# A change to a kernel

A Trainium2 kernel in Tile for eight cores. Each change is traced through the code before it is run; then its result is given, and at the end why.

## The inputs

From the reference program:

~~~python
D_MODEL = 1024
BATCH = 1
SEQ = 128
DEPTH = 2
DEC_BATCH = 1
DEC_SEQ = 128
PAST_LEN = 128
GRID_W = 64
N_HEADS = 4
QK_NOPE = 128
QK_ROPE = 64
V_DIM = 128
Q_LORA = 384
KV_LORA = 256
POOL_W = 512
POOL_GROUPS = 4
POOL_WINDOWS = (2, 4, 8, 16)
POOL_CH = POOL_W // POOL_GROUPS
D_MIX = N_HEADS * V_DIM + POOL_W
D_IN = Q_LORA + KV_LORA + QK_ROPE + POOL_W
D_FF = 2816
N_EXPERTS = 8
TOP_K = 2
D_FF_EXPERT = 3584
N_DENSE = (DEPTH + 1) // 2
N_MOE = DEPTH // 2
ROPE_BASE = 10000.0
EPS = 1e-6
Q_BLOCK = 128
kernel_name = "hymba_mla_pool_prefix_dit_step"
_drawn_inputs = setup_float32
def setup_float32(seed: int = 0) -> dict:
    key = jax.random.key(0)
    ks = iter(jax.random.split(key, 32))
    f32 = jnp.float32
    def nrm(shape, fan_in, mult=1.0):
        return jax.random.normal(next(ks), shape, f32) * (mult * fan_in ** -0.5)
    def gain(shape):
        return 1.0 + 0.02 * jax.random.normal(next(ks), shape, f32)
    return {
        "x_prompt": jax.random.normal(next(ks), (BATCH, SEQ, D_MODEL), f32),
        "x_sample": jax.random.normal(next(ks), (DEC_BATCH, DEC_SEQ, D_MODEL), f32),
        "c": jax.random.normal(next(ks), (DEC_BATCH, D_MODEL), f32),
        "cache_ckv": jax.random.normal(next(ks), (DEC_BATCH, DEPTH, PAST_LEN, KV_LORA), f32),
        "cache_kpe": jax.random.normal(next(ks), (DEC_BATCH, DEPTH, PAST_LEN, QK_ROPE), f32),
        "c_ctx": jax.random.normal(next(ks), (D_MODEL,), f32),
        "norm1_g": gain((DEPTH, D_MODEL)),
        "norm2_g": gain((DEPTH, D_MODEL)),
        "w_ada": nrm((DEPTH, D_MODEL, 6 * D_MODEL), D_MODEL, 0.5),
        "b_ada": 0.02 * jax.random.normal(next(ks), (DEPTH, 6 * D_MODEL), f32),
        "w_in": nrm((DEPTH, D_MODEL, D_IN), D_MODEL),
        "q_norm_g": gain((DEPTH, Q_LORA)),
        "kv_norm_g": gain((DEPTH, KV_LORA)),
        "w_uq": nrm((DEPTH, Q_LORA, N_HEADS * (QK_NOPE + QK_ROPE)), Q_LORA),
        "w_ukv": nrm((DEPTH, KV_LORA, N_HEADS * (QK_NOPE + V_DIM)), KV_LORA),
        "w_pool": nrm((DEPTH, POOL_GROUPS, POOL_CH, POOL_CH), POOL_CH),
        "pool_scale": gain((DEPTH, POOL_W)),
        "w_out": nrm((DEPTH, D_MIX, D_MODEL), D_MIX),
        "ffn_w_gate": nrm((N_DENSE, D_MODEL, D_FF), D_MODEL),
        "ffn_w_up": nrm((N_DENSE, D_MODEL, D_FF), D_MODEL),
        "ffn_w_down": nrm((N_DENSE, D_FF, D_MODEL), D_FF),
        "moe_w_router": nrm((N_MOE, D_MODEL, N_EXPERTS), D_MODEL),
        "moe_w_gate": nrm((N_MOE, N_EXPERTS, D_MODEL, D_FF_EXPERT), D_MODEL),
        "moe_w_up": nrm((N_MOE, N_EXPERTS, D_MODEL, D_FF_EXPERT), D_MODEL),
        "moe_w_down": nrm((N_MOE, N_EXPERTS, D_FF_EXPERT, D_MODEL), D_FF_EXPERT),
        "final_norm_g": gain((D_MODEL,)),
    }
def setup_float32(seed=0):
    import zlib
    import numpy as np
    out = dict(_drawn_inputs(seed))
    spreads = {}
    factors = {'cache_kpe': 3.466,
     'norm1_g': 2.874,
     'norm2_g': 3.145,
     'q_norm_g': 7.433,
     'kv_norm_g': 2.89,
     'pool_scale': 5.742,
     'final_norm_g': 2.796}
    for name, (base, spread) in spreads.items():
        noise = np.random.default_rng([zlib.crc32(name.encode()), seed]).standard_normal(out[name].shape)
        drawn = base * np.exp(spread * noise) if base else spread * noise
        out[name] = __import__('jax').numpy.asarray(drawn.astype(out[name].dtype))
    for name, factor in factors.items():
        out[name] = (out[name] * factor).astype(out[name].dtype)
    return out
def setup_inputs():
    return {k: jnp.asarray(v).astype(jnp.bfloat16) for k, v in setup_float32(0).items()}
~~~

## The kernel

This version passes the check below. Parts that the changes do not touch are left out, as marked.

~~~python
from contextlib import ExitStack
import ml_dtypes
import numpy as np
from concourse import mybir, bass
AF = mybir.ActivationFunctionType
ALU = mybir.AluOpType
AX = mybir.AxisListType
ET = mybir.EngineType
BF = mybir.dt.bfloat16
F32 = mybir.dt.float32
G = [list(range(8))]
# ... lines 12 to 18 stand in the diff
(E_SEL, E_OH, E_NEG, E_OWN, E_TB, E_SC, F_END) = (0, 8, 16, 24, 32, 40, 48)
def _table():
    t = np.zeros((8, 128, E_END), np.float32)
    f = np.zeros((8, 128, F_END), np.float32)
    half = 32
    tok = np.arange(128)
    fr = 10000.0 ** (-np.arange(0, half, 2, dtype=np.float32) / half)
    ar = (tok // 64).astype(np.float32)[:, None] * fr
    ac = (tok % 64).astype(np.float32)[:, None] * fr
# ... lines 28 to 34 left out
    for r in range(8):
# ... lines 36 to 48 left out
        f[r, :, E_SEL:E_SEL + 8] = (i[:, None] % 8 == j[None, :])
# ... lines 50 to 76 left out
def kernel(tc, ins, outs):
    nc = tc.nc
    V, S, GP, PE = nc.vector, nc.scalar, nc.gpsimd, nc.tensor
    SYNC = mybir.DependencyInfo(mybir.DependencyClass.Sync, mybir.DependencyReason.DATA)
    FB = [(0, 128), (128, 128), (256, 96)]
    def load(out, in_, limit=None):
# ... lines 83 to 95 left out
        recent.append((b.ins.name, n))
# ... lines 97 to 102 left out
    with ctx:
        P = ctx.enter_context(tc.sbuf_pool(name="p", bufs=1))
        WK = ctx.enter_context(tc.sbuf_pool(name="wk", bufs=2))
        RG = ctx.enter_context(tc.sbuf_pool(name="ring", bufs=NSLOT))
        PG = ctx.enter_context(tc.psum_pool(name="pg", bufs=3))
        p1 = ctx.enter_context(ExitStack())
        PA = p1.enter_context(tc.psum_pool(name="pa", bufs=1))
        PS = p1.enter_context(tc.psum_pool(name="ps", bufs=2))
        ctx.enter_context(tc.manual_schedule(engines={ET.PE, ET.Activation, ET.DVE, ET.Pool, ET.SP}))
        def T(shape, dt, name):
            return P.tile(list(shape), dt, name=name)
        def pg(dt=F32):
            return PG.tile([128, 512 if dt == F32 else 1024], dt, name="g")
        PSp = [PS]
        def ps(dt=F32, w=512):
            return PSp[0].tile([128, w], dt, name="s")
# ... lines 119 to 124 left out
        sV = (pidV >> 2).with_bounds(min_val=0, max_val=1)
# ... lines 126 to 131 left out
        S.dma_start(out=t16[:], in_=t16d[:, :])
# ... lines 133 to 140 left out
        S.dma_start(out=vt1[0:96, :], in_=ins["b_ada"].rearrange("l (k p) -> (l k) p", p=128))
        S.dma_start(out=vt1[96:112, :], in_=ins["norm1_g"].rearrange("l (k p) -> (l k) p", p=128))
        tab = T([128, E_END], F32, "tab")
        fl = T([128, F_END], F32, "fl")
# ... lines 145 to 147 left out
        nc.sync.dma_start(out=fl[:], in_=fld[bass.ds(pidS, 1), :, :].rearrange("a p f -> p (a f)"))
# ... lines 149 to 152 left out
        GP.dma_start(out=vtb[8:14, :], in_=ins["q_norm_g"].rearrange("l (k p) -> (l k) p", p=128))
        GP.dma_start(out=vtb[14:18, :], in_=ins["kv_norm_g"].rearrange("l (k p) -> (l k) p", p=128))
        GP.dma_start(out=vtb[18:20, :], in_=ins["pool_scale"][:, :])
        GP.dma_start(out=vtb[20:36, :], in_=ins["norm2_g"].rearrange("l (k p) -> (l k) p", p=128))
        GP.dma_start(out=vtb[0:8, :], in_=ins["final_norm_g"][:].rearrange("(k p) -> k p", p=128))
        W = [{} for _ in range(2)]
        def load_in(l):
            w = W[l]
# ... lines 161 to 168 left out
        def load_u(l):
            w = W[l]
            src = ins["w_in"][l].rearrange("(k p) c -> p k c", p=128)
            w["u"] = cut(small, 1024 * l, 8, 128)
            load(w["u"], src[:, :, bass.ds(pid4 * 128 + 704, 128)])
        def load_small(l):
            w = W[l]
            w["uq"] = cut(small, 3072 + 576 * l, 3, 192)
            load(w["uq"], ins["w_uq"][l].rearrange("(k p) c -> p k c", p=128))
            w["ukv"] = cut(small, 4224 + 512 * l, 2, 256)
            load(w["ukv"], ins["w_ukv"][l].rearrange("(k p) c -> p k c", p=128))
# ... lines 180 to 185 left out
        def load_out(l):
            w = W[l]
# ... lines 188 to 191 left out
        wfd = cut(slots[3], 0, 3, 1024)
        wr = T([128, 8], BF, "wr")
        load_in(0)
        def moe_pieces():
            for ci in range(NCH):
                t = slot()
                wg, wu, wd = cut(t, 0, 8, 256), cut(t, 2048, 8, 256), cut(t, 4096, 2, 1024)
                chunks.append((wg, wu, wd))
                f0 = ci * 256
                for d_, nm in ((wg, "moe_w_gate"), (wu, "moe_w_up")):
                    src = ins[nm][0, 0].rearrange("(k p) f -> p k f", p=128)
                    for h_ in range(2):
                        yield d_[:, 4 * h_:4 * h_ + 4, :], src[:, 4 * h_:4 * h_ + 4, f0:f0 + 256]
                src = ins["moe_w_down"][0, 0, f0:f0 + 256].rearrange("(k p) c -> p k c", p=128)
                for h_ in range(2):
                    yield wd[:, h_:h_ + 1, :], src[:, h_:h_ + 1, :]
        chunks = []
        pieces = moe_pieces()
        def moe_load(n, limit=None):
            for _ in range(n):
                nxt = next(pieces, None)
                if nxt is None:
                    return
                load(nxt[0], nxt[1], limit)
        def win1():
            load_small(0)
            load_u(0)
            nc.sync.dma_start(out=tab[:], in_=tabd[bass.ds(pidS, 1), :, :].rearrange("a p f -> p (a f)"))
            for h_ in range(2):
                load(wadaB0[:, 4 * h_:4 * h_ + 4], adas[0][:, 4 * h_:4 * h_ + 4, bass.ds(pidS * 512 + 2048, 512)])
            for h_ in range(4):
                load(wada1[:, 2 * h_:2 * h_ + 2], adas[1][:, 2 * h_:2 * h_ + 2, bass.ds(pidS * 768, 768)])
# ... lines 224 to 227 left out
                load(wfg[:, 4 * h_:4 * h_ + 4], fgs[:, 4 * h_:4 * h_ + 4])
            for h_ in range(4):
                load(wfu[:, 2 * h_:2 * h_ + 2], fus[:, 2 * h_:2 * h_ + 2], TRICKLE)
        def win2():
# ... lines 232 to 254 stand in the diff
        kc = T([128, 8], F32, "kc")
        for i, v_ in enumerate([1024 * EPS, 384 * EPS, 256 * EPS, 0.5 * float(np.log(2.0)), float(np.log(16.0)), 0.0]):
            V.memset(kc[:, i:i + 1], v_)
        K1024, K384, K256, KL2, KL16, K0 = [kc[:, i:i + 1] for i in range(6)]
        wsrc = T([128, 512], BF, "wsrc")
        V.memset(wsrc[:], 0.5)
        ones = T([128, 128], BF, "ones")
# ... lines 262 to 269 stand in the diff
        sgs = [T([128, C], BF, f"sg{i}") for i in range(2)]
# ... lines 271 to 278 stand in the diff
        CS = tab[:, E_CS:E_CS + 128]
        def warm(n):
            for i in range(n):
                PE.matmul(WPS[:], lhsT=wsrc[:, 0:128], rhs=wsrc[:], start=True, stop=True)
        lnt = [0]
        def rpow(dst, src, bias, e, post=K0):
            n = dst.shape[0]
            tmp = WK.tile([128, 256], F32, name="lntmp")
            t_ = tmp[0:n, 0:dst.shape[1]]
            S.activation(t_, src, AF.Ln, bias=bias[0:n])
            S.activation(dst, t_, AF.Exp, bias=post[0:n], scale=e)
        def ag(dst, src, pat, kind="repeat"):
            with tc.collective(replica_groups=G, shared_outs=list(dst), sems=len(dst)) as cc:
                incs = []
                for d, s_, p_, sem in zip(dst, src, pat, cc.sems):
                    kw = {"rearrange": p_} if p_.startswith("A2A") is True else {"repeat": p_}
                    if p_.startswith("A2A"):
                        kw = {"rearrange": p_[4:]}
                    incs.append(cc.remote_dma_broadcast_einops(d, s_, remote_sem=sem, **kw))
                for d, i_, sem in zip(dst, incs, cc.sems):
                    cc.wait_inc(sem, i_, acquire=[d])
        AGP = "R p f -> S p R f"
        ROWS = "R p f -> S (R p) f"
        A2A = "A2A R p S f -> S p R f"
        mod = [T([128, 48, 2], F32, f"mod{l}") for l in range(2)]
        S.preload_act_table_set("silu_and_others")
        warm(4)
        cond = T([128, 2, 8], BF, "cond")
        tp = ps(BF)
        PE.transpose(tp[:, 0:16], vta[:], ident[0:16, 0:16])
        S.activation(cond[:], tp[:, 0:16], AF.Silu)
        S.preload_act_table_set("natural_log_exp_and_others")
        warm(4)
        v1T = T([128, 112], F32, "v1T")
        tp = ps(BF)
        PE.transpose(tp[:, 0:112], vt1[:], ident[0:112, 0:112])
        V.tensor_copy(v1T[:], tp[:, 0:112])
        def ada_pe(w, nb):
            p = ps()
# ... lines 318 to 324 left out
        def add_bias(l, raw, b0, n):
            return V.tensor_tensor(mod[l][:, b0:b0 + n, :], raw.rearrange("p r (b c) -> p (r b) c", c=2),
                            v1T[:, 48 * l + b0:48 * l + b0 + n].unsqueeze(2).to_broadcast([128, n, 2]), ALU.add)
        stA = T([128, 4], F32, "stA")
        rvA = T([128, 8, 4], F32, "rvA")
        ada_mm(wadaA0, 2, stA[:])
        ag([rvA[:]], [stA[:]], [AGP])
        idA = T([128, 2, 128], BF, "idA")
# ... lines 333 to 339 stand in the diff
                    PE.matmul((ACB if h_ else ACA)[:, (k % 4) * 128:(k % 4 + 1) * 128], lhsT=xin[:, s, k * 128:(k + 1) * 128], rhs=idA[:, s, :],
                              start=(s == 0), stop=(s == 1))
            hv = (ACB if h_ else ACA)[:].rearrange("p (a b) -> p a b", a=4)
            b = V.tensor_copy(xT[:, 4 * h_:4 * h_ + 4, :], hv)
            S.activation(sqx[:, 4 * h_:4 * h_ + 4, :], hv, AF.Square)
        window(b, win1)
        xown = T([128, 2, 128], BF, "xown")
        V.tensor_copy(xown[:], xin[:, :, bass.ds(pidV * 128, 128)])
        nps = ps()
        for k in range(8):
            PE.matmul(nps[:, 0:128], lhsT=ones[:], rhs=sqx[:, k, :], start=(k == 0), stop=(k == 7))
        Rb0 = T([128, 128], BF, "Rb0")
        rpow(Rb0[:], nps[:, 0:128], K1024, -0.5)
        tp = ps(BF)
        for s in range(2):
            PE.transpose(tp[:, s * 128:(s + 1) * 128], xown[:, s, :], ident)
        xres = T([128, 2, 128], F32, "xA")
        V.tensor_copy(xres[:], tp[:, 0:256])
        xn = T([128, 8, 128], BF, "o1")
        V.tensor_tensor(xn[:], xT[:], Rb0[:].unsqueeze(1).to_broadcast([128, 8, 128]), ALU.mult)
        vbT = T([128, 36], F32, "vbT")
        tp = ps(BF)
        PE.transpose(tp[:, 0:36], vtb[:], ident[0:36, 0:36])
        V.tensor_copy(vbT[:], tp[:, 0:36])
# ... lines 364 to 372 left out
        V.tensor_scalar(mrow[0:1, 128:256], ones[0:1, :], fl[0:1, E_SC + 4:E_SC + 5], None, ALU.mult)
        si = T([128, C], BF, "si")
        GP.memset(si[:], 0.0)
        GP.memset(si[32:33, :], 1.0)
        def perm(dst, src):
            d = dst.rearrange("p k (a b c) -> p k a b c", a=2, b=2)
            s_ = src.rearrange("p k (a b c) -> p k a b c", a=2, b=2)
            for a in range(2):
                V.tensor_copy(d[:, :, a, 0, :], s_[:, :, a, 1, :])
# ... lines 382 to 400 stand in the diff
            for j in range(2):
                PE.transpose(tp[:, j * 128:(j + 1) * 128], w["cckv"][:, j * 128:(j + 1) * 128], ident)
            PE.transpose(tp[:, 256:384], w["ckpe"][:].rearrange("p a b -> p (a b)"), ident)
            V.tensor_copy(cT[:], tp[:, 0:256])
            V.tensor_copy(kk[:, 128:256], tp[:, 256:384])
            p = ps()
            for j in range(2):
                PE.matmul(p[:, 0:128], lhsT=w["ukv"][:, j, 0:128], rhs=cT[:, j, :], start=(j == 0), stop=(j == 1))
            for j in range(2):
                PE.matmul(p[:, 128:256], lhsT=cT[:, j, :], rhs=w["ukv"][:, j, 128:256], start=(j == 0), stop=(j == 1))
            V.tensor_copy(kT[:, 128:256], p[:, 0:128])
            V.tensor_copy(v[:, 1, :], p[:, 128:256])
# ... lines 413 to 419 stand in the diff
        prep_kr(0)
        warm(5)
        add_bias(0, rvA[:], 0, 16)
        def scale32(l, g, b0, name):
            t = T([128, 8, 2], F32, name)
            V.scalar_tensor_tensor(t[:], mod[l][:, b0:b0 + 8, :], 1.0, g.unsqueeze(2).to_broadcast([128, 8, 2]), ALU.add, ALU.mult)
# ... lines 426 to 428 left out
        V.tensor_scalar(gs1o[:], gs1[:, :, bass.ds(sV, 1)].rearrange("p k a -> p (k a)"), 32.0, None, ALU.mult)
        sh1o = T([128, 8], F32, "sh1o")
        V.tensor_copy(sh1o[:], mod[0][:, 0:8, bass.ds(sV, 1)].rearrange("p k a -> p (k a)"))
        H0 = T([128, 8, 128], BF, "H")
# ... lines 433 to 437 left out
        def mixer(l, H, st, early, mid, mid2, wait_work):
            w = W[l]
            q2t = pg()
            PR = {"kr": ACA[:, 0:128], 3: ACA[:, 128:256], 4: ACA[:, 256:384],
                  0: ACB[:, 0:128], 1: ACB[:, 128:256], 2: q2t[:, 0:128]}
            def shift(b):
                c0 = 640 if b == "kr" else b * 128
                PE.matmul(PR[b], lhsT=st["brow"][0:1, c0:c0 + 128], rhs=st["rinv"], start=False, stop=True)
            def proj(b):
                o = PR[b]
                for k in range(8):
                    lw = w["kr"][:, k, :] if b == "kr" else w["in"][:, k, b * 128:(b + 1) * 128]
                    PE.matmul(o, lhsT=lw, rhs=H[:, k, :], start=(k == 0), stop=(k == 7 and st is None))
                if st is not None:
# ... lines 452 to 455 left out
            kv = ACA[:, 128:384].rearrange("p (a b) -> p a b", a=2)
            q01 = ACB[:, 0:256].rearrange("p (a b) -> p a b", a=2)
            if st is None:
                proj(3)
                proj(4)
                proj("kr")
            else:
                for i, b in enumerate((3, 4, "kr")):
                    for k in range(8):
                        lw = w["kr"][:, k, :] if b == "kr" else w["in"][:, k, b * 128:(b + 1) * 128]
                        PE.matmul(PR[b], lhsT=lw, rhs=H[:, k, :], start=(i == 0 and k == 0), stop=False, skip_group_check=True)
                    if i == 0:
                        st.update(st["make"]())
                for b in (3, 4, "kr"):
                    c0 = 640 if b == "kr" else b * 128
                    PE.matmul(PR[b], lhsT=st["brow"][0:1, c0:c0 + 128], rhs=st["rinv"], start=False, stop=True, skip_group_check=True)
            V.tensor_copy(cT[:, 3:5, :], kv)
            S.activation(sq[:, 3:5, :], kv, AF.Square)
            V.tensor_tensor(ks[:], PR["kr"], CS if st is None else st["CSR"], ALU.mult)
# ... lines 475 to 481 left out
            sp_ = ps()
            for k in range(2):
                PE.matmul(sp_[:, 0:128], lhsT=ones[:], rhs=sq[:, 3 + k, :], start=(k == 0), stop=(k == 1 and st is None))
            if st is not None:
                PE.matmul(sp_[:, 0:128], lhsT=ones[0:1, :], rhs=st["eprow"], start=False, stop=True)
            rkv = T([128, 128], F32, "m_rkv")
            rpow(rkv[:], sp_[:, 0:128], K256 if st is None else K0, -0.5, KL16)
            kp = pg()
            for k in range(2):
                PE.matmul(kp[:, 0:128], lhsT=w["ukvs"][:, k, 0:128], rhs=cT[:, 3 + k, :], start=(k == 0), stop=(k == 1))
            for k in range(2):
                PE.matmul(kp[:, 128:256], lhsT=cT[:, 3 + k, :], rhs=w["ukvs"][:, k, 128:256], start=(k == 0), stop=(k == 1))
# ... lines 494 to 497 left out
            V.tensor_tensor(w["kT"][:, 0:128], kp[:, 0:128], rkv[:], ALU.mult)
            u_ = pg()
            for k in range(8):
                PE.matmul(u_[:, 0:128], lhsT=H[:, k, :], rhs=w["u"][:, k, :], start=(k == 0), stop=(k == 7))
            u = T([128, 128], BF, "m_u")
            qp = pg()
            for b in range(2):
                for k in range(3):
                    PE.matmul(qp[:, b * 128:(b + 1) * 128], lhsT=w["uqs"][:, k, b * 128:(b + 1) * 128],
                              rhs=cT[:, k, :], start=(k == 0), stop=(k == 2))
            S.copy(w["kk"][:, 0:128], kp[:, 256:384])
            qr = T([128, 128], BF, "m_qr")
            qn = T([128, 128], BF, "m_qn")
            S.copy(qn[:], qp[:, 0:128])
            V.tensor_tensor(qr[:], qp[:, 128:256], CS, ALU.mult)
            if st is None:
                V.tensor_copy(u[:], u_[:, 0:128])
            else:
                V.tensor_scalar(u[:], u_[:, 0:128], st["rtok"], None, ALU.mult)
# ... lines 517 to 521 left out
            rpow(rs[:], sp_[:, 128:130], K384 if st is None else st["lnb"], -0.5, KL2)
            sc = pg()
            PE.matmul(sc[:, 0:256], lhsT=ones[0:1, :], rhs=mrow[:], start=True, stop=False)
            PE.matmul(sc[:, 0:256], lhsT=qn[:], rhs=w["kT"][:], start=False, stop=False)
            PE.matmul(sc[:, 0:256], lhsT=qr[:], rhs=w["kk"][:], start=False, stop=True)
            u2 = ps()
# ... lines 528 to 537 left out
            S.activation(w["v"][:, 0, :], kp[:, 128:256], AF.Copy, scale=rs[:, 1:2])
            S.activation(mix[:, 1, :], u2[:, 128:256], AF.Copy, scale=psc[l])
# ... lines 540 to 545 left out
            pt = ps(BF)
            for j in range(2):
                PE.transpose(pt[:, j * 128:(j + 1) * 128], pn[:, j * 128:(j + 1) * 128], ident)
            pT = T([128, 256], BF, "m_pT")
            V.tensor_copy(pT[:], pt[:, 0:256])
            op = pg()
# ... lines 552 to 558 stand in the diff
                V.scalar_tensor_tensor(cn[:, k, :], rkv[:], kg[l][:, k:k + 1], cT[:, 3 + k, :], ALU.mult, ALU.mult)
            tp = ps(BF)
            for k in range(2):
                PE.transpose(tp[:, k * 128:(k + 1) * 128], cn[:, k, :], ident)
            PE.transpose(tp[:, 256:320], w["kk"][0:64, 0:128], ident[0:64, 0:64])
            oc = T([128, 320], BF, f"oc{l}")
            V.tensor_copy(oc[:], tp[:, 0:320])
            w["oc"] = oc
            wait_work()
            ma = mixa[:].rearrange("p (s h) (j t) -> p s h j t", s=2, j=2)
            yp = pg()
            yv = yp[:, 0:256].rearrange("p (s t) -> p s t", s=2)
# ... lines 571 to 576 left out
            return yp
# ... lines 578 to 587 left out
        def fold_base(gs, base):
            xg_ = T([128, 2, 128], F32, "xgs")
            for s in range(2):
                GP.tensor_scalar(xg_[:, s, :], base[:, s, :], gs[:, s:s + 1], None, ALU.mult)
            return xg_
        def residual(dst, yp, base, g):
            for s in range(2):
                V.scalar_tensor_tensor(dst[:, s, :], yp[:, s * 128:(s + 1) * 128], g[:, s:s + 1], base[:, s, :], ALU.mult, ALU.add)
        def stat_row(x):
            sq = T([128, 256], BF, "srsq")
            S.activation(sq[:], x[:].rearrange("p a b -> p (a b)"), AF.Square)
            p = ps()
            PE.matmul(p[0:1, 0:256], lhsT=ones[:, 0:1], rhs=sq[:], start=True, stop=True)
            r = T([1, 256], F32, "srrow")
            S.copy(r[:], p[0:1, 0:256])
# ... lines 603 to 606 left out
        mmB = {}
        def mid0():
            mmB["p"] = ada_pe(wadaB0, 4)
# ... lines 610 to 616 stand in the diff
                for k in range(8):
                    PE.matmul(p[0:cn, n * i_:n * i_ + n], lhsT=lw(k), rhs=sh(k), start=(k == 0), stop=(k == 7))
            t = T([128, 32], BF, "brt")
            V.memset(t[:], 0.0)
            nb = len(blocks)
            V.tensor_copy(t[:, 0:n * nb], p[:, 0:n * nb])
            tp = ps(BF, 1024)
            for i_, (lw, c0, cn) in enumerate(blocks):
                PE.transpose(tp[0:n, c0:c0 + cn], t[0:cn, n * i_:n * i_ + n], ident[0:cn, 0:cn])
            tot = blocks[-1][1] + blocks[-1][2]
            V.tensor_copy(dst, tp[0:n, 0:tot])
        st1 = T([128, 12], F32, "st1")
        rv1 = T([128, 8, 12], F32, "rv1")
        def wait0():
            add_bias(0, rvB[:], 16, 32)
            cx["g1"] = own_pair(mod[0][:, bass.ds(pidV + 16, 1), :], "g1o0")
            gs2 = scale32(0, n2[0], 32, "gs2_0")
            cx["g2"] = own_pair(mod[0][:, bass.ds(pidV + 40, 1), :], "g2o0")
            cx["f"] = prep_fold("f0", cx["g1"], gs2[:, bass.ds(pidV, 1), :].rearrange("p a c -> p (a c)"), xres, 32.0)
            cx["xg"] = fold_base(cx["f"][0], xres)
            V.tensor_copy(YX[:, :, 256:258], mod[0][:, 24:32, :])
            ada_mm(wada1, 6, st1[:])
            ag([rv1[:]], [st1[:]], [AGP])
        yp = mixer(0, H0, None, lambda: prep_small(0), mid0, mid02, wait0)
        Y = T([128, 2, 128], BF, "Y")
        residual(Y, yp, cx["xg"], cx["f"][1])
# ... lines 643 to 653 stand in the diff
                for k in range(8):
                    b = PE.matmul(t_[0:fn, 0:258], lhsT=wf[:, k, f0:f0 + fn], rhs=YX[:, k, :], start=(k == 0), stop=(k == 7))
                    if fi == 0 and bi == 0 and k == 0:
# ... lines 657 to 663 stand in the diff
            um = WK.tile([128, 256], F32, name="um")
            bb = WK.tile([128, 4], F32, name="bb")
            V.tensor_tensor(gm[0:fn], gp[0:fn, 0:256], Rb[0:fn], ALU.mult)
            V.tensor_copy(bb[0:fn, 0:2], gp[0:fn, 256:258])
            V.tensor_tensor(um[0:fn], upp[0:fn, 0:256], Rb[0:fn], ALU.mult)
            V.tensor_copy(bb[0:fn, 2:4], upp[0:fn, 256:258])
# ... lines 670 to 690 stand in the diff
        g2ob = own_pair(mod[1][:, bass.ds(pidV + 40, 1), :], "g2o1")
        sh2o = own_pair(mod[1][:, bass.ds(pidV + 24, 1), :], "sh2o")
        f1 = prep_fold("f1", cx["g2"], gs1b[:, bass.ds(pidV, 1), :].rearrange("p a c -> p (a c)"), x1, 32.0)
        f2 = prep_fold("f2", g1ob, gs2b[:, bass.ds(pidV, 1), :].rearrange("p a c -> p (a c)"), None, 32.0)
        fgo = T([128, 2], F32, "fgo")
        V.tensor_scalar(fgo[:], fg[:, bass.ds(pidV, 1)].to_broadcast([128, 2]), 32.0, None, ALU.mult)
# ... lines 697 to 710 stand in the diff
                b = PE.matmul(p[:, 0:256], lhsT=ident, rhs=t[:, r, :], start=(r == 0), stop=(r == 7))
                if f is not None and r == 0:
                    window(b, f)
            return p
# ... lines 715 to 736 stand in the diff
            R1 = T([128, 129], F32, "R1")
            rpow(R1[:], p[:, 0:129], K1024, -0.5)
            eprow = T([1, 128], BF, "eprow")
            V.tensor_scalar(eprow[:], p[0:1, 0:128], 1024 * EPS, 256 * EPS / 1024, ALU.add, ALU.mult)
            lnb = T([128, 1], F32, "lnb")
            V.tensor_scalar(lnb[:], p[:, 128:129], 1024 * EPS, 384 * EPS / 1024, ALU.add, ALU.mult)
            CSR = T([128, 128], F32, "CSR")
# ... lines 744 to 768 stand in the diff
        PE.matmul(lgp[0:8, 256:258], lhsT=wrf[:], rhs=sh2o[:], start=True, stop=True)
# ... lines 770 to 776 stand in the diff
            PE.transpose(tp[:, s * 128:(s + 1) * 128], Yh[:, s, :], identf[:])
# ... lines 778 to 787 stand in the diff
        for s in range(2):
            PE.matmul(p[:, 16 + s * 8:24 + s * 8], lhsT=LA[:, 256 + s:257 + s].to_broadcast([64, 128]), rhs=selb32[0:64], start=True, stop=True)
        for s in range(2):
            b = PE.matmul(p[:, s * 8:s * 8 + 8], lhsT=LA[:, s * 128:(s + 1) * 128], rhs=selb32[0:64], start=True, stop=True)
        for s in range(2):
            PE.matmul(p[:, 32 + s:33 + s], lhsT=RA[:, s * 128:(s + 1) * 128], rhs=onesf[:, 0:1], start=True, stop=True)
# ... lines 794 to 796 left out
        S.preload_act_table_set("silu_and_others")
        lb = T([128, 2, 2, 8], F32, "lb")
        lbp = p[:, 16:32].rearrange("p (s e) -> p s e", s=2)
        for i, o_ in enumerate((E_NEG, E_OWN)):
            V.tensor_tensor(lb[:, i], lbp, fl[:, o_:o_ + 8].unsqueeze(1).to_broadcast([128, 2, 8]), ALU.add)
# ... lines 802 to 809 left out
        for s in range(2):
            V.scalar_tensor_tensor(junk[:], lg[:, 0, s, :], mo[:, 1, s:s + 1], fl[:, E_TB:E_TB + 8], ALU.subtract, ALU.is_ge, accum_out=cntb[:, s:s + 1])
        selb = T([128, 2], BF, "selb")
        V.tensor_scalar(selb[:], cntb[:], 1.5, None, ALU.is_lt)
        p = ps()
# ... lines 815 to 822 left out
        n0 = T([1, 1], F32, "n0")
        off = T([128, 2], F32, "off")
        V.tensor_scalar(off[:], selb[:], -1e4, 1e4, ALU.mult, ALU.add)
# ... lines 826 to 833 stand in the diff
        for s in range(2):
            V.tensor_scalar(Sb[:, s, :], iota[:], pos[:, s:s + 1], None, ALU.is_equal)
        dv = T([128, 4], F32, "dv")
        GP.tensor_tensor(dv[:, 0:2], mo[:, 1, :], mo[:, 0, :], ALU.subtract)
        S.activation(dv[:, 2:4], dv[:, 0:2], AF.Tanh, scale=0.5)
        regs = {}
        for nm, e in (("pe", PE), ("act", S), ("dve", V)):
            n_ = e.value_load(cnt[0:1, 0:1], min_val=1, max_val=C)
            r0, r1 = e.shape_register(4), e.shape_register(5)
            e.move_shape([r0, r1], [[(1, n_)], [(1, n_), (C, 4)]])
            regs[nm] = (r0, r1)
# ... lines 845 to 862 stand in the diff
        gsl = T([128, 2], F32, "gsl")
        def slot_maps():
            tp = ps(BF)
            for j in range(2):
                for s in range(2):
                    PE.transpose(tp[:, j * 256 + s * 128:j * 256 + (s + 1) * 128], Sb[:, s, j * 128:(j + 1) * 128], ident)
            V.tensor_copy(ST[:], tp[:, 0:512].rearrange("p (a b) -> p a b", a=2))
            p = ps()
            for j in range(2):
                for s in range(2):
# ... lines 873 to 882 stand in the diff
            for b in range(2):
                fi = 2 * ci + b
                t_ = pg()
# ... lines 886 to 892 stand in the diff
                S.activation(dyn(uu[:], "act"), dyn(t_[:, C:2 * C], "act"), AF.Copy)
                V.tensor_tensor(hh[:], sg[:], uu[:], ALU.mult)
                hs[fi] = (hh, wd[:, b, :])
                if fi:
# ... lines 897 to 917 stand in the diff
                    S.activation(ys[:, j, 0:512], tpf[:, 0:512], AF.Copy, scale=gsl[:, j:j + 1])
        for dp in range(4):
            t_ = pg()
            for d in range(2):
                k = 2 * dp + d
# ... lines 923 to 930 stand in the diff
        tp = pg(BF)
        for s in range(2):
            PE.transpose(tp[:, s * 128:(s + 1) * 128], Zb[:, s, :], ident)
        x3 = T([128, 2, 128], F32, "xA")
        residual(x3, yp, x1b, g2ob)
        Zt = T([128, 256], BF, "Zt")
        S.copy(Zt[:], tp[:, 0:256])
        sq = T([128, 2, 128], BF, "sq3")
        S.activation(sq[:], x3[:], AF.Square)
        p = pg()
        for s in range(2):
# ... lines 942 to 948 stand in the diff
        V.tensor_reduce(rr[:], SA[:].rearrange("p r s -> p s r"), AX.X, ALU.add)
        r3 = T([128, 2], F32, "r3")
        rpow(r3[:], rr[:], K1024, -0.5)
        o = T([128, 8, 128], BF, "o0")
        V.tensor_scalar(o[:], ZA[:, :, 0:128], r3[:, 0:1], None, ALU.mult)
        S.dma_start(out=outs[0][0], in_=o[:].rearrange("p a b -> p (a b)"))
        o = T([128, 8, 128], BF, "o1")
        V.tensor_scalar(o[:], ZA[:, :, 128:256], r3[:, 1:2], None, ALU.mult)
        nc.sync.dma_start(out=outs[1][0], in_=o[:].rearrange("p a b -> p (a b)"))
~~~

## The check

Each version is built for the chip and then run in the instruction-level simulator with its race detector on. The run must end, and the outputs must be finite and agree with the reference within bounds. A version can fail by a data race, a semaphore race, a deadlock, NaN or inf, wrong values, a read of memory that it has not written, or a refusal by the build. The simulator fills memory that was never written with NaN and refuses most reads of bytes that still belong to an earlier tile. Tile gives a tile its slot at its first write; tiles of one tag take their slots in the order in which the code first writes them, while other ready work may be reordered; a deadlock over slots is found when the kernel is built.

## Change 1, to the kernel above

~~~diff
--- before.py
+++ after.py
@@ -12,7 +12,7 @@
 EPS = 1e-6
 C = 256
 NCH = 14
-NSLOT = 8
+NSLOT = 11
 HEAD = 1.3e6
 TRICKLE = 0.8e6
 (E_CS, E_INV, E_BAND, E_END) = (0, 128, 256, 384)
@@ -232,23 +232,23 @@
             for i_ in range(2):
                 load(wfd[:, i_, :], ins["ffn_w_down"][0, i_ * 128:(i_ + 1) * 128])
             load(wfd[0:96, 2, :], ins["ffn_w_down"][0, 256:352])
-            moe_load(4, TRICKLE)
+            moe_load(8, TRICKLE)
         def win3():
             load_small(1)
             load_in(1)
             load_u(1)
-            moe_load(4)
+            moe_load(8)
             moe_load(4, TRICKLE)
         def win4():
             load_out(1)
             load(wr[:], ins["moe_w_router"][0])
-            moe_load(2)
+            moe_load(4)
             moe_load(4, TRICKLE)
         def win5():
-            moe_load(10)
-            moe_load(4, TRICKLE)
+            moe_load(14)
+            moe_load(6, TRICKLE)
         def win6():
-            moe_load(3)
+            moe_load(4)
             moe_load(4, TRICKLE)
         def win7():
             moe_load(100)
@@ -262,8 +262,9 @@
         V.memset(ones[:], 1.0)
         x15 = T([128, 1], BF, "x15")
         V.memset(x15[:], 1.5)
-        onesf = T([8, 128], F32, "onesf")
-        V.memset(onesf[:], 1.0)
+        onesF = T([128, 128], F32, "onesF")
+        V.memset(onesF[:], 1.0)
+        onesf = onesF[0:8, :]
         ACA = PA.tile([128, 512], F32, name="aca")
         ACB = PA.tile([128, 512], F32, name="acb")
         WPS = PA.tile([128, 512], F32, name="wps")
@@ -271,8 +272,6 @@
         us = [T([128, C], BF, f"us{i}") for i in range(2)]
         for t_ in sgs + us:
             GP.memset(t_[:], 0.0)
-        yT = T([128, 8, C], BF, "yT")
-        GP.memset(yT[:], 0.0)
         iota = T([128, C], F32, "iota")
         GP.iota(iota[:], [[1, C]], base=0, channel_multiplier=0, allow_small_or_imprecise_dtypes=True)
         ident, ff, up = t16[:, 0:128], t16[:, 128:256], t16[:, 256:384]
@@ -333,7 +332,7 @@
         for s in range(2):
             V.tensor_scalar(idA[:, s, :], ident, fl[:, E_SC + s:E_SC + s + 1], None, ALU.mult)
         xT = T([128, 8, 128], BF, "o0")
-        sqx = T([128, 8, 128], BF, "xsc")
+        sqx = T([128, 8, 128], BF, "H")
         for h_ in range(2):
             for k in range(4 * h_, 4 * h_ + 4):
                 for s in range(2):
@@ -382,19 +381,19 @@
                 V.tensor_copy(d[:, :, a, 1, :], s_[:, :, a, 0, :])
         def prep_small(l):
             w = W[l]
-            uq = T([128, 3, 256], BF, f"uqs{l}")
+            uq = T([128, 3, 256], BF, "m_uqs")
             for k in range(3):
                 V.tensor_scalar(uq[:, k, 0:192], w["uq"][:, k, :], qg[l][:, k:k + 1], None, ALU.mult)
             perm(uq[:, :, 192:256], uq[:, :, 128:192])
             w["uqs"] = uq
-            ukv = T([128, 2, 256], BF, f"ukvs{l}")
+            ukv = T([128, 2, 256], BF, "m_ukvs")
             for k in range(2):
                 V.tensor_scalar(ukv[:, k, 0:128], w["ukv"][:, k, 0:128], kg[l][:, k:k + 1], None, ALU.mult)
                 V.tensor_scalar(ukv[:, k, 128:256], w["ukv"][:, k, 128:256], kg[l][:, k:k + 1], float(np.sqrt(192.0)), ALU.mult, ALU.mult)
             w["ukvs"] = ukv
-            kT = T([128, 256], BF, f"kT{l}")
-            kk = T([128, 256], BF, f"kk{l}")
-            v = T([128, 2, 128], BF, f"v{l}")
+            kT = T([128, 256], BF, "m_kT")
+            kk = T([128, 256], BF, "m_kk")
+            v = T([128, 2, 128], BF, "m_v")
             cT = T([128, 2, 128], BF, "m_ccT")
             V.tensor_copy(w["ckpe"][:, 1, :], w["ckpe"][:, 0, :])
             tp = ps(BF)
@@ -413,7 +412,7 @@
             w["kT"], w["kk"], w["v"] = kT, kk, v
         def prep_kr(l):
             w = W[l]
-            kr = T([128, 8, 128], BF, f"kr{l}")
+            kr = T([128, 8, 128], BF, "m_kr")
             V.tensor_copy(kr[:, :, 0:64], w["kpe"])
             perm(kr[:, :, 64:128], w["kpe"])
             w["kr"] = kr
@@ -552,7 +551,7 @@
             for j in range(2):
                 PE.matmul(op[:, 0:128], lhsT=w["v"][:, j, :], rhs=pT[:, j * 128:(j + 1) * 128], start=(j == 0), stop=(j == 1))
             V.tensor_copy(mix[:, 0, :], op[:, 0:128])
-            mixa = T([128, 8, 256], BF, "m_mixa")
+            mixa = T([128, 8, 256], BF, "bigA")
             ag([mixa[:]], [mix[:].rearrange("p a b -> p (a b)")], [AGP])
             cn = T([128, 2, 128], BF, "m_cn")
             for k in range(2):
@@ -610,7 +609,8 @@
         def mid02():
             V.tensor_copy(stB[:], mmB["p"][:, 0:8])
             ag([rvB[:]], [stB[:]], [AGP])
-        YX = T([128, 8, 258], BF, "YX")
+        GP.memset(T([128, 256], F32, "RAf")[:], 0.0)
+        YX = T([128, 2064], BF, "bigC")[:].rearrange("p (a b) -> p a b", a=8)
         def bias_rows(dst, blocks, sh, n):
             p = ps()
             for i_, (lw, c0, cn) in enumerate(blocks):
@@ -643,11 +643,16 @@
         x1 = T([128, 2, 128], F32, "x1")
         residual(x1, yp, xres, cx["g1"])
         row = stat_row(x1)
-        RA = T([8, 256], F32, "RA")
-        ag([YX[:, :, 0:256], RA[:]], [Y[:].rearrange("p a b -> p (a b)"), row[:]], [AGP, ROWS])
-        warm(4)
+        RA = T([128, 256], F32, "RAf")
+        ag([YX[:, :, 0:256], RA[0:8, :]], [Y[:].rearrange("p a b -> p (a b)"), row[:]], [AGP, ROWS])
+        warm(6)
         Rb = T([128, 256], F32, "Rb2")
         hid = T([128, 3, 256], BF, "hid")
+        sh1b = T([128, 8], BF, "sh1b")
+        def fill0():
+            add_bias(1, rv1[:], 0, 48)
+            V.tensor_copy(sh1b[:], mod[1][:, 0:8, bass.ds(sV, 1)].rearrange("p k a -> p (k a)"))
+        fill = [fill0, lambda: prep_kr(1)]
         for fi, (f0, fn) in enumerate(FB):
             gp, upp = pg(), pg()
             for (t_, wf, bi) in ((gp, wfg, 0), (upp, wfu, 1)):
@@ -657,7 +662,7 @@
                         window(b, win3)
                 if fi == 0 and bi == 0:
                     p = ps()
-                    PE.matmul(p[:, 0:256], lhsT=onesf[:], rhs=RA[:], start=True, stop=True)
+                    PE.matmul(p[:, 0:256], lhsT=onesF[:], rhs=RA[:], start=True, stop=True)
                     rpow(Rb[:], p[:, 0:256], K1024, -0.5)
                     S.preload_act_table_set("silu_and_others")
             gm = WK.tile([128, 256], F32, name="gm")
@@ -670,21 +675,31 @@
             for s in range(2):
                 cs = slice(s * 128, (s + 1) * 128)
                 S.activation(gm[0:fn, cs], gm[0:fn, cs], AF.Silu, bias=bb[0:fn, s:s + 1])
+            if fi < 2:
+                fill[fi]()
             for s in range(2):
                 cs = slice(s * 128, (s + 1) * 128)
                 V.scalar_tensor_tensor(hid[0:fn, fi, cs], um[0:fn, cs], bb[0:fn, 2 + s:3 + s], gm[0:fn, cs], ALU.add, ALU.mult)
-        fp = T([128, 8, 256], BF, "part")
+        fp = T([128, 8, 256], BF, "bigA")
+        outp = [ACA, ACB, pg(), pg()]
+        def fdown(dp, fis):
+            for d in range(2):
+                for fi in fis:
+                    fn = FB[fi][1]
+                    PE.matmul(outp[dp][:, d * 256:(d + 1) * 256], lhsT=wfd[0:fn, fi, (2 * dp + d) * 128:(2 * dp + d + 1) * 128],
+                              rhs=hid[0:fn, fi, :], start=(fi == 0 and d == 0), stop=(fi == 2), skip_group_check=True)
+        for dp in range(3):
+            fdown(dp, (0, 1))
         for dp in range(4):
-            t_ = pg()
-            for d in range(2):
-                for fi, (f0, fn) in enumerate(FB):
-                    PE.matmul(t_[:, d * 256:(d + 1) * 256], lhsT=wfd[0:fn, fi, (2 * dp + d) * 128:(2 * dp + d + 1) * 128],
-                              rhs=hid[0:fn, fi, :], start=(fi == 0), stop=(fi == 2))
-            (V.tensor_copy if dp % 2 else S.copy)(fp[:, 2 * dp:2 * dp + 2, :], t_[:].rearrange("p (a b) -> p a b", a=2))
+            fdown(dp, (2,) if dp < 3 else (0, 1, 2))
+            (V.tensor_copy if dp % 2 else S.copy)(fp[:, 2 * dp:2 * dp + 2, :], outp[dp][:].rearrange("p (a b) -> p a b", a=2))
         S.preload_act_table_set("natural_log_exp_and_others")
-        fr = T([128, 8, 256], BF, "a2ar")
+        fr = T([128, 8, 256], BF, "bigB")
         ag([fr[:]], [fp[:]], [A2A])
-        add_bias(1, rv1[:], 0, 48)
+        brow = T([1, 768], BF, "brow")
+        blocks = [(lambda k, c=c: W[1]["in"][:, k, c * 128:(c + 1) * 128], c * 128, 128) for c in range(5)]
+        blocks.append((lambda k: W[1]["kr"][:, k, :], 640, 128))
+        bias_rows(brow[:], blocks, lambda k: sh1b[:, k:k + 1], 1)
         gs1b = scale32(1, n1[1], 8, "gs1_1")
         g1ob = own_pair(mod[1][:, bass.ds(pidV + 16, 1), :], "g1o1")
         gs2b = scale32(1, n2[1], 32, "gs2_1")
@@ -697,14 +712,15 @@
         f3g = T([128, 2], F32, "f3g")
         V.tensor_tensor(f3g[:], fgo[:], g2ob[:], ALU.mult)
         xg1 = fold_base(f1[0], x1)
-        prep_kr(1)
-        sh1b = T([128, 8], BF, "sh1b")
-        V.tensor_copy(sh1b[:], mod[1][:, 0:8, bass.ds(sV, 1)].rearrange("p k a -> p (k a)"))
-        brow = T([1, 768], BF, "brow")
-        blocks = [(lambda k, c=c: W[1]["in"][:, k, c * 128:(c + 1) * 128], c * 128, 128) for c in range(5)]
-        blocks.append((lambda k: W[1]["kr"][:, k, :], 640, 128))
-        warm(2)
-        bias_rows(brow[:], blocks, lambda k: sh1b[:, k:k + 1], 1)
+        wrf = T([128, 8], F32, "wrf")
+        sh2r = T([128, 8, 128], BF, "o1")
+        GP.memset(sh2r[:], 0.0)
+        sh2b = T([128, 8, 64], BF, "sh2b")
+        GP.memset(sh2b[:], 0.0)
+        V.tensor_tensor(sh2b[:, :, 0:1], mod[1][:, 24:32, 0:1], mod[1][:, 24:32, 1:2], ALU.subtract)
+        V.tensor_copy(sh2b[:, :, 32:33], mod[1][:, 24:32, 1:2])
+        identf = T([128, 128], F32, "identf")
+        selb32 = fl[:, E_SEL:E_SEL + 8]
         def sum8(t, f=None):
             p = pg()
             for r in range(8):
@@ -715,22 +731,26 @@
         yp = sum8(fr, win4)
         Y = T([128, 2, 128], BF, "Y")
         residual(Y, yp, xg1, f1[1])
-        Yd = T([128, 8, 128], BF, "Yd")
+        Yd = T([128, 8, 128], BF, "o0")
         V.tensor_copy(Yd[:].rearrange("p (s h) t -> p s h t", s=2), Y[:].unsqueeze(2).to_broadcast([128, 2, 4, 128]))
         x2 = T([128, 2, 128], F32, "xA")
         residual(x2, yp, x1, cx["g2"])
         row = stat_row(x2)
         H1 = T([128, 8, 128], BF, "H")
-        RA1 = T([8, 256], F32, "RA")
-        ag([H1[:], RA1[:]], [Yd[:], row[:]], [A2A, ROWS])
+        RA1 = T([128, 256], F32, "RAf")[0:8, :]
+        ag([H1[:], RA1], [Yd[:], row[:]], [A2A, ROWS])
         prep_small(1)
+        tp = ps(BF, 1024)
+        for k in range(8):
+            PE.transpose(tp[0:64, k * 128:(k + 1) * 128], sh2b[:, k, :], ident)
+        V.tensor_copy(sh2r[0:64], tp[0:64, 0:1024].rearrange("p (a b) -> p a b", a=8))
         warm(3)
         window(PE.matmul(WPS[:, 0:128], lhsT=H1[:, 0, :], rhs=ident, start=True, stop=True), win5)
         def make():
             RAo = T([8, 128], F32, "RAo")
             V.tensor_copy(RAo[:], RA1[:, bass.ds(sV * 128, 128)])
             p = ps()
-            PE.matmul(p[:, 0:128], lhsT=onesf[:], rhs=RAo[:], start=True, stop=True)
+            PE.matmul(p[:, 0:128], lhsT=onesf, rhs=RAo[:], start=True, stop=True)
             PE.matmul(p[:, 128:129], lhsT=RAo[:], rhs=onesf[:, 0:1], start=True, stop=True)
             rinv1 = T([1, 128], BF, "rinv1")
             rpow(rinv1[:], p[0:1, 0:128], K1024, 0.5)
@@ -744,25 +764,13 @@
             V.tensor_tensor(CSR[:], R1[:, 0:128], CS, ALU.mult)
             return dict(rinv=rinv1[:], CSR=CSR[:], rtok=R1[:, 128:129], eprow=eprow[:], lnb=lnb[:])
         st = dict(brow=brow, make=make)
-        wrf = T([128, 8], F32, "wrf")
-        sh2r = T([128, 8, 128], BF, "sh2r")
-        GP.memset(sh2r[:], 0.0)
-        sh2b = T([128, 8, 64], BF, "sh2b")
-        GP.memset(sh2b[:], 0.0)
-        identf = T([128, 128], F32, "identf")
-        selb32 = fl[:, E_SEL:E_SEL + 8]
-        def wait1():
+        def early1():
             V.tensor_copy(wrf[:], wr[:])
             V.tensor_copy(identf[:], ident)
-            V.tensor_tensor(sh2b[:, :, 0:1], mod[1][:, 24:32, 0:1], mod[1][:, 24:32, 1:2], ALU.subtract)
-            V.tensor_copy(sh2b[:, :, 32:33], mod[1][:, 24:32, 1:2])
+        def wait1():
             cx["xg2"] = fold_base(f2[0], x2)
-            tp = ps(BF, 1024)
-            for k in range(8):
-                PE.transpose(tp[0:64, k * 128:(k + 1) * 128], sh2b[:, k, :], ident)
-            V.tensor_copy(sh2r[0:64], tp[0:64, 0:1024].rearrange("p (a b) -> p a b", a=8))
-            warm(2)
-        yp = mixer(1, H1, st, lambda: None, lambda: None, lambda: None, wait1)
+            warm(3)
+        yp = mixer(1, H1, st, early1, lambda: None, lambda: None, wait1)
         Yh = T([128, 2, 128], F32, "Yh")
         residual(Yh, yp, cx["xg2"], f2[1])
         lgp = ps()
@@ -770,7 +778,7 @@
         PE.matmul(lgp[0:8, 0:256], lhsT=wrf[:], rhs=Yh[:].rearrange("p a b -> p (a b)"), start=True, stop=True)
         lgs = T([8, 258], F32, "lgs")
         S.copy(lgs[:], lgp[0:8, 0:258])
-        x1b = T([128, 2, 128], F32, "x1b")
+        x1b = T([128, 2, 128], F32, "x1")
         residual(x1b, yp, x2, g1ob)
         tp = ps()
         for s in range(2):
@@ -778,10 +786,10 @@
         row = stat_row(x1b)
         Yt = T([128, 2, 128], BF, "Y")
         V.tensor_copy(Yt[:], tp[:, 0:256].rearrange("p (a b) -> p a b", a=2))
-        YTA = T([128, 8, 256], BF, "YA")
-        RA = T([8, 256], F32, "RA")
+        YTA = T([128, 8, 256], BF, "bigB")
+        RA = T([128, 256], F32, "RAf")[0:8, :]
         LA = T([64, 258], F32, "LA")
-        ag([LA[:], RA[:], YTA[:]], [lgs[:], row[:], Yt[:].rearrange("p a b -> p (a b)")], [ROWS, ROWS, AGP])
+        ag([LA[:], RA, YTA[:]], [lgs[:], row[:], Yt[:].rearrange("p a b -> p (a b)")], [ROWS, ROWS, AGP])
         xg3 = fold_base(fgo, x1b)
         warm(4)
         p = ps()
@@ -826,8 +834,8 @@
         V.tensor_copy(n0[:], p[0:1, 3:4])
         pos = T([128, 2], F32, "pos")
         V.tensor_tensor(pos[:], off[:], p[:, 0:2], ALU.add)
-        Sr = T([128, 2, C], BF, "Sr")
-        Sb = T([128, 2, C], BF, "Sb")
+        Sr = WK.tile([128, 2, C], BF, name="gm")
+        Sb = WK.tile([128, 2, C], BF, name="um")
         for s in range(2):
             V.tensor_scalar(Sr[:, s, :], iota[:], pos[:, s:s + 1], rt6[:, s:s + 1], ALU.is_equal, ALU.mult)
         V.tensor_scalar(si[0:1, :], iota[0:1, :], n0[:, 0:1], None, ALU.is_lt)
@@ -845,18 +853,19 @@
         p1.close()
         PY = ctx.enter_context(tc.psum_pool(name="py", bufs=1, reuse_waits="tile"))
         PSp[0] = ctx.enter_context(tc.psum_pool(name="ps2", bufs=1, reuse_waits="tile"))
-        YAC = PY.tile([128, 8, C], F32, name="yac")
+        yac = [PY.tile([128, 4, C], F32, name=f"yac{i}") for i in range(2)]
         def dyn(ap, e, i=0):
             return ap.shape_from_register(regs[e][i])
-        xg = T([128, 8, C], BF, "xg")
+        xg = [T([128, 8, 128], BF, n_)[:].rearrange("p (a b) c -> p a (b c)", b=2) for n_ in ("o0", "H")]
         for k in range(8):
+            o_ = yac[k // 4][:, k % 4, :]
             for s in range(2):
-                PE.matmul(dyn(YAC[:, k, :], "pe"), lhsT=YTA[:, k, s * 128:(s + 1) * 128], rhs=dyn(Sr[:, s, :], "pe"), start=(s == 0), stop=False)
-            PE.matmul(dyn(YAC[:, k, :], "pe"), lhsT=sh2r[:, k, :], rhs=dyn(si[:], "pe"), start=False, stop=True)
+                PE.matmul(dyn(o_, "pe"), lhsT=YTA[:, k, s * 128:(s + 1) * 128], rhs=dyn(Sr[:, s, :], "pe"), start=(s == 0), stop=False)
+            PE.matmul(dyn(o_, "pe"), lhsT=sh2r[:, k, :], rhs=dyn(si[:], "pe"), start=False, stop=True)
             if k == 3:
-                S.activation(dyn(xg[:, 0:4, :], "act", 1), dyn(YAC[:, 0:4, :], "act", 1), AF.Copy)
+                S.activation(dyn(xg[0], "act", 1), dyn(yac[0][:], "act", 1), AF.Copy)
             if k == 7:
-                V.tensor_copy(dyn(xg[:, 4:8, :], "dve", 1), dyn(YAC[:, 4:8, :], "dve", 1))
+                V.tensor_copy(dyn(xg[1], "dve", 1), dyn(yac[1][:], "dve", 1))
         gtb = T([128, 2], BF, "gtb")
         GP.tensor_scalar(gtb[:], dv[:, 2:4], 0.5, 0.5, ALU.mult, ALU.add)
         ST = T([128, 2, 256], BF, "ST")
@@ -873,10 +882,11 @@
                     PE.matmul(p[:, j:j + 1], lhsT=Sb[:, s, j * 128:(j + 1) * 128], rhs=gtb[:, s:s + 1], start=(s == 0), stop=(s == 1))
             V.tensor_copy(gsl[:], p[:, 0:2])
         hs = {}
+        yT = [T([128, 8, 128], BF, n_)[:].rearrange("p (a b) c -> p a (b c)", b=2) for n_ in ("m_kr", "o1")]
         def down(fi):
             hh, wd = hs.pop(fi)
             for d in range(8):
-                PE.matmul(dyn(YAC[:, d, :], "pe"), lhsT=wd[:, d * 128:(d + 1) * 128], rhs=dyn(hh[:], "pe"),
+                PE.matmul(dyn(yac[d // 4][:, d % 4, :], "pe"), lhsT=wd[:, d * 128:(d + 1) * 128], rhs=dyn(hh[:], "pe"),
                           start=(fi == 0 and d % 2 == 0), stop=(fi == 2 * NCH - 1), skip_group_check=True)
         for ci in range(NCH):
             wg, wu, wd = chunks[ci]
@@ -886,7 +896,7 @@
                 for h_, w_ in ((0, wg), (1, wu)):
                     for k in range(8):
                         PE.matmul(dyn(t_[:, h_ * C:(h_ + 1) * C], "pe"), lhsT=w_[:, k, b * 128:(b + 1) * 128],
-                                  rhs=dyn(xg[:, k, :], "pe"), start=(k == 0), stop=(k == 7))
+                                  rhs=dyn(xg[k // 4][:, k % 4, :], "pe"), start=(k == 0), stop=(k == 7))
                 sg, uu = sgs[fi % 2], us[fi % 2]
                 S.activation(dyn(sg[:], "act"), dyn(t_[:, 0:C], "act"), AF.Silu)
                 hh = WK.tile([128, C], BF, name="hh")
@@ -897,21 +907,23 @@
                     down(fi - 1)
             if ci == 1:
                 slot_maps()
+            if ci == 2:
+                for t_ in yT:
+                    GP.memset(t_, 0.0)
             if ci == 3:
                 for l in range(2):
                     GP.dma_start(out=outs[2][0, l], in_=W[l]["oc"][:, 0:256])
                     GP.dma_start(out=outs[3][0, l], in_=W[l]["oc"][:, 256:320])
         down(2 * NCH - 1)
-        S.preload_act_table_set("natural_log_exp_and_others")
-        S.activation(dyn(yT[:, 0:4, :], "act", 1), dyn(YAC[:, 0:4, :], "act", 1), AF.Copy)
-        V.tensor_copy(dyn(yT[:, 4:8, :], "dve", 1), dyn(YAC[:, 4:8, :], "dve", 1))
-        ys = T([128, 2, 1024], BF, "ys")
-        ypart = T([128, 8, 256], BF, "part")
+        S.activation(dyn(yT[0], "act", 1), dyn(yac[0][:], "act", 1), AF.Copy)
+        V.tensor_copy(dyn(yT[1], "dve", 1), dyn(yac[1][:], "dve", 1))
+        ys = T([128, 8, 256], BF, "bigB")[:].rearrange("p (j a) b -> p j (a b)", j=2)
+        ypart = T([128, 8, 256], BF, "bigA")
         for j in range(2):
             for hf in range(2):
                 tpf = pg(BF)
                 for d in range(4):
-                    PE.transpose(tpf[:, d * 128:(d + 1) * 128], yT[:, 4 * hf + d, j * 128:(j + 1) * 128], ident)
+                    PE.transpose(tpf[:, d * 128:(d + 1) * 128], yT[hf][:, d, j * 128:(j + 1) * 128], ident)
                 if hf:
                     V.tensor_scalar(ys[:, j, 512:1024], tpf[:, 0:512], gsl[:, j:j + 1], None, ALU.mult)
                 else:
@@ -923,8 +935,9 @@
                 for j in range(2):
                     PE.matmul(t_[:, d * 256:(d + 1) * 256], lhsT=ys[:, j, k * 128:(k + 1) * 128], rhs=ST[:, j, :], start=(j == 0), stop=(j == 1))
             (V.tensor_copy if dp % 2 else S.copy)(ypart[:, 2 * dp:2 * dp + 2, :], t_[:].rearrange("p (a b) -> p a b", a=2))
-        yr = T([128, 8, 256], BF, "a2ar")
-        ag([yr[:]], [ypart[:]], [A2A])
+        yr = T([128, 2064], BF, "bigC")[:, 0:2048].rearrange("p (a b) -> p a b", a=8)
+        ag([yr], [ypart[:]], [A2A])
+        S.preload_act_table_set("natural_log_exp_and_others")
         yp = sum8(yr)
         Zb = T([128, 2, 128], BF, "Y")
         residual(Zb, yp, xg3, f3g)
@@ -942,7 +955,7 @@
             PE.matmul(p[:, s:s + 1], lhsT=sq[:, s, :], rhs=ones[:, 0:1], start=True, stop=True)
         sc_ = T([128, 2], F32, "sc3")
         V.tensor_copy(sc_[:], p[:, 0:2])
-        ZA = T([128, 8, 256], BF, "YA")
+        ZA = T([128, 8, 256], BF, "bigB")
         SA = T([128, 8, 2], F32, "SA")
         ag([ZA[:], SA[:]], [Zt[:], sc_[:]], [AGP, AGP])
         rr = T([128, 2], F32, "rr")
~~~

### Trace

1. The hunks in order.
- `NSLOT` 8 to 11: tag of pool "ring".
- win2 to win6: more `moe_load` pieces.
- `onesF` [128,128] F32, with `onesf = onesF[0:8, :]`.
- The early `yT` and its memset go.
- `sqx` moves to tag "H".
- Per-layer `uqs`, `ukvs`, `kT`, `kk`, `v`, `kr` become shared tags "m_*".
- `mixa`, `fp`, `ypart` share "bigA". `fr`, `YTA`, `ys`, `ZA` share "bigB". `YX`, `yr` share "bigC".
- An unnamed tile of tag "RAf" is memset; `RA` becomes [128,256] of "RAf", gathered into rows 0:8.
- `fill` moves `add_bias(1)`, `sh1b` and `prep_kr(1)` into the FFN loop.
- The `Rb` matmul contracts `onesF` with `RA[:]`.
- `fdown` uses ACA, ACB and two "g" tiles.
- `bias_rows`, `sh2b`, `sh2r` move; `sh2r` takes "o1".
- `Yd` takes "o0"; `x1b` takes "x1"; `Sr`, `Sb` take WK "gm", "um".
- `YAC` is split in two; `xg` takes "o0" and "H"; the new `yT` takes "m_kr" and "o1".
- The last table preload moves behind the final A2A.

2. Space. The ring tile holds 4096 + 2*1024 = 6144 BF elements per partition, 12288 B, so three more slots add 36864 B. Freed:
- `yT` 4096, "xsc" 2048, second `uqs` 1536, `ukvs` 1024, `kT`, `kk`, `v` 512 each, `kr` 2048;
- "m_mixa", "part", "a2ar", "YX", "YA", "ys" (24608) against three big tags (12320): 12288;
- "Yd" 2048, "sh2r" 2048, "x1b" 1024, `Sr` and `Sb` 2048, `xg` 4096.

The sum is 35840, so the net growth is 1024 B. The absolute total needs lines left out, so nothing is claimed from it beyond the small growth.

3. Do the enlarged load windows ask for a ring slot too early? Each chunk has 4 + 2 = 6 pieces. The old cumulative pieces after win2 to win6 are 4, 12, 18, 32, 39, which begin 1, 2, 3, 6, 7 chunks. The new ones are 8, 20, 28, 48, 56, which begin 2, 4, 5, 8, 10 chunks. With three more slots, new chunk i takes the place of old chunk i-3. The new counts never exceed the old by more than 3, so no chunk waits for a later release than its old counterpart did.

4. `onesf = onesF[0:8, :]` is an AP. `lhsT=onesf` gives K=8, M=128, and `onesf[:, 0:1]` still works. `V.memset(onesF[:], 1.0)` writes all 128 rows before any read.

5. Tag "H": `sqx` is last read by the `nps` matmuls, before `H0`; then come `H1` and `xg[1]`. Each predecessor's last printed read precedes the next first write. "o0" goes `xT`, `Yd`, `xg[0]`, `o`; "o1" goes `xn`, `sh2r`, `yT[1]`, `o`. `sh2r` is last read by the gather matmuls with `rhs=dyn(si[:], "pe")`, while `yT` is memset at `ci == 2`. The code order holds no slot cycle here.

6. Shared "m_*" tags: `prep_small(1)` follows mixer 0, and `prep_kr(1)` runs in `fill[1]`, also after mixer 0, the last user of layer 0's `kr`. Layer 1's `kr` is read by `bias_rows` and mixer 1, before `yT[0]` takes the slot. `W[l]["oc"]` keeps its own tag per layer, so the late output DMAs read nothing reused.

7. `fill` on VectorE. `fill0` reads `rv1`, gathered in `wait0`, earlier in the code. `prep_kr(1)` needs `w["kpe"]`, loaded by `load_in(1)` in win3, opened by the first gate matmul. Can that stop PE? For fi=2, `gp` takes the slot of fi=0's `upp`, and `upp` that of fi=1's `gp`; VectorE reads both before `fill[1]`. PE therefore reaches the end of fi=2 without it. Where `load_in(1)` puts its data is left out, so that part stays undecided.

8. `fdown` banks. The "g" sequence is fi0: g0,g1; fi1: g2,g0; fi2: g1,g2; `outp[2]` = g0, `outp[3]` = g1. For dp=2, g0 was fi1's `upp`, read by `um` and `bb` earlier. Accumulation: d=0, fi=0 has `start` and clears the bank's bits; d=1, fi=0 has no start, finds its columns clear and overwrites. Then fi=1 and fi=2 add. The Trainium skill's PSUM page describes this as a valid idiom for groups in disjoint columns. For dp=3 the same order runs in one call. With ACA, ACB, WPS, three "g" and two "s", eight banks are used, as before.

9. `RA`. The writes and reads are:
- `GP.memset(T([128, 256], F32, "RAf")[:], 0.0)` writes 128 rows through one tile object, then drops it.
- `RA = T([128, 256], F32, "RAf")` makes another tile; `T` is `return P.tile(list(shape), dt, name=name)`, with no cache in it.
- `ag([YX[:, :, 0:256], RA[0:8, :]], ...)` writes rows 0 to 7 of the second tile.
- `PE.matmul(p[:, 0:256], lhsT=onesF[:], rhs=RA[:], ...)` reads rows 0 to 127.

Who writes rows 8 to 127 of `RA` under that name? The pattern ROWS, "R p f -> S (R p) f", gives 8 rows from eight cores with one row each. No other printed line names `RA` between the gather and the matmul. The zeros came through the first tile, which shared the single slot of the tag (`bufs=1`).

10. Does the physical address save it? The bytes do hold 0.0, so the arithmetic would be right. The check, however, refuses most reads of bytes that still belong to an earlier tile. Rows 8 to 127 (120 rows of 1024 B) were last written by the memset tile, and the second tile took the slot at its first write, which covers only rows 0:8. The matmul's K is 128 because both operands have 128 partitions, so the read happens on every core, at fi=0 and bi=0. This does not close: it is a read of another tile's data, on every schedule.

11. The later "RAf" tiles are cut as `[0:8, :]` (`RA1`, and the last `RA`), with only 8 rows read. They are not affected.

12. Remaining places.
- `YX` as [128,2064] viewed with a=8 gives 258 columns; 0:256 are gathered and 256:258 copied in `wait0`.
- `yr` is 2048 columns, rearranged to 8 by 256.
- `yac` is 2 tiles of 4096 B, two banks each, so 4 + 3 + 1 = 8.
- `xg` and `yT` halves are [128,4,256] with step 256, matching the (C, 4) shape register.
- `Sr` and `Sb` are 1024 B, the size of the `gm` and `um` slots, whose earlier uses ended in the FFN.
- `x1b` on "x1": the readers of `x1` (`row`, `xg1`, `x2`) come earlier.

None adds a fault.

13. Weighing. Slot order, ring counts and PSUM groups hold in the printed lines; space and the placement of `load_in(1)` rest partly on lines left out. The certain fault is step 9: the first FFN block's norm matmul reads rows 8 to 127 of a tile that has only rows 0 to 7 written. The forecast is a refused read there.

Verdict before the run: it reads memory that it has not written, or goes out of bounds (chance of passing: 6 in 100).

### Result

The version read memory that it had not written, or went out of bounds.

~~~text
concourse.bass_interp.WorkerFailure: Worker process crashed during simulation: 1 (exit code 1), 2 (exit code 1), 4 (exit code 1), 5 (exit code 1), 6 (exit code 1), 7 (exit code 1), 8 (exit code 1)
Worker 1 raised RuntimeError: Attempt to read data for sbuf tensor RAf_662 (id: 98) accessed memory that's potentially conflicting with
- RAf_335 (line 113, id: 56)
(The other workers' errors are in this exception's `raised`, and on stderr.)
~~~

## Trying a fix

Step 9 found this fault. RAf_662 is the tile bound to RA, and RAf_335 is the unnamed memset tile whose bytes the 128-row matmul reads below row 8. One tile must carry both zeros and gathered rows; binding it before the memset keeps the K=128 product.

~~~diff
--- before.py
+++ after.py
@@ -610,5 +610,6 @@
             V.tensor_copy(stB[:], mmB["p"][:, 0:8])
             ag([rvB[:]], [stB[:]], [AGP])
-        GP.memset(T([128, 256], F32, "RAf")[:], 0.0)
+        RAf = T([128, 256], F32, "RAf")
+        GP.memset(RAf[:], 0.0)
         YX = T([128, 2064], BF, "bigC")[:].rearrange("p (a b) -> p a b", a=8)
         def bias_rows(dst, blocks, sh, n):
@@ -644,5 +645,5 @@
         residual(x1, yp, xres, cx["g1"])
         row = stat_row(x1)
-        RA = T([128, 256], F32, "RAf")
+        RA = RAf
         ag([YX[:, :, 0:256], RA[0:8, :]], [Y[:].rearrange("p a b -> p (a b)"), row[:]], [AGP, ROWS])
         warm(6)
~~~

The matmul now reads rows 0:8 from the gather and rows 8:128 from the memset, all in one tile, and the slot and its size stay the same. The gather now overwrites bytes this same tile memset, so peers' writes must be ordered after the memset through the collective's readiness. The later tiles of the tag read only their eight rows. The remaining risk is a fault in the later half, which the stopped run never reached. Chance of passing: 77 in 100.

The patched version passed the check.

The patched version passes, so the gather into a tile already memset brought no race or deadlock. The patch puts the memset, the gather and the read on one tile with no instruction or slot added, and the 128-row product stays. By the printed code the same memset, gather and matmul still work on the same bytes, so the patch ends the refusal and is not shown to change any value. The later "RAf" tiles are cut to the eight gathered rows, so they need no mending. The two hunks were tested only together, and the patched version was not run on a chip.

## Why change 1 failed

The rule that decides is the check's own: most reads of bytes that still belong to an earlier tile are refused, this matmul's among them, and a shared tag hands over an address but not the contents. Before the change, `RA` was `T([8, 256], F32, "RA")` against an 8-row `onesf`, so the gather wrote every row that the matmul read.

On a chip the code shows the same address holding zeros in those rows, with the gather rewriting only rows 0 to 7, so the sum would likely be right and only the checker objects (not run). That presumes the memset is ordered before the matmul, through the slot release and the gather.

The trace in hindsight. The forecast was right: steps 9 and 10 are the deciding steps, and the message confirms both. Step 7's "PE therefore reaches the end of fi=2 without it" holds for `fill[1]`: fi=2's `gp` reuses fi=0's `upp` and its `upp` reuses fi=1's `gp`, as in step 8's listing, and VectorE reads both ahead of `fill[1]`. The reads of fi=1's `gp` do stand behind `fill[0]`, which step 7 does not say.

Step 2 left the absolute total unformed and step 7 left the `load_in(1)` placement undecided; the patched version settles both for the simulator.

To carry over. When a buffer is zeroed in advance so that a later wide read can cover rows that a gather does not write, check that the memset, the gather and the read all go through the same tile object, not merely the same tag.
